# A change to a kernel

A Trainium2 kernel in Tile for eight cores. Each change is traced through the code before it is run; then its result is given, and at the end why.

## The inputs

From the reference program:

~~~python
D_MODEL = 1024
BATCH = 1
SEQ = 1024
DEPTH = 2
GRID_W = 64
CTX_LEN = 256
HEAD_DIM = 64
EPS = 1e-6
NEG_INF = -1e30
A_HEADS = 8
A_KV_HEADS = 2
A_GROUP = A_HEADS // A_KV_HEADS
A_WINDOW = 128
A_BLOCK = 128
A_WIDTH = A_HEADS * HEAD_DIM
A_KV_WIDTH = A_KV_HEADS * HEAD_DIM
ROPE_BASE = 10000.0
B_GROUPS = 4
B_WIDTH = B_GROUPS * HEAD_DIM
CONV_W = 3
R_HEADS = 4
R_WIDTH = R_HEADS * HEAD_DIM
R_CHUNK = 128
F_GROUPS = 4
F_WIDTH = F_GROUPS * HEAD_DIM
N_BRANCH = 4
IN_NAMES = ("a_q", "a_k", "a_v", "a_z", "b_u", "b_b", "b_c", "b_z", "r_q", "r_k", "r_v", "r_z", "f_u", "f_z", "merge")
IN_SIZES = (A_WIDTH, A_KV_WIDTH, A_KV_WIDTH, A_WIDTH, B_WIDTH, B_WIDTH, B_WIDTH, B_WIDTH,
            R_WIDTH, R_WIDTH, R_WIDTH, R_WIDTH, F_WIDTH, F_WIDTH, N_BRANCH * D_MODEL)
IN_WIDTH = sum(IN_SIZES)
CTX_KV_NAMES = ("a_k", "a_v", "r_k", "r_v")
kernel_name = "hybrid_gated_branch_diffusion_trunk"
_drawn_inputs = setup_float32
def setup_float32(seed: int = 0) -> dict:
    key = jax.random.key(0)
    ks = jax.random.split(key, 18)
    f32 = jnp.float32
    def nrm(k, shape, scale):
        return jax.random.normal(k, shape, f32) * scale
    decay_base = jnp.log(2.0 ** (5.0 + jnp.arange(R_HEADS, dtype=f32)) - 1.0)
    return {
        "x": nrm(ks[0], (BATCH, SEQ, D_MODEL), 1.0),
        "c": nrm(ks[1], (BATCH, D_MODEL), 1.0),
        "ctx": nrm(ks[2], (BATCH, CTX_LEN, D_MODEL), 1.0),
        "c_ctx": nrm(ks[3], (D_MODEL,), 1.0),
        "w_ada": nrm(ks[4], (DEPTH, D_MODEL, 3 * D_MODEL), 0.5 * D_MODEL ** -0.5),
        "b_ada": nrm(ks[5], (DEPTH, 3 * D_MODEL), 0.02),
        "norm_pre": 1.0 + nrm(ks[6], (DEPTH, D_MODEL), 0.05),
        "norm_post": 1.0 + nrm(ks[7], (DEPTH, D_MODEL), 0.05),
        "w_in": nrm(ks[8], (DEPTH, D_MODEL, IN_WIDTH), D_MODEL ** -0.5),
        "attn_sink": nrm(ks[9], (DEPTH, A_HEADS), 0.5),
        "conv_w": nrm(ks[10], (DEPTH, CONV_W, B_WIDTH), CONV_W ** -0.5),
        "conv_b": nrm(ks[11], (DEPTH, B_WIDTH), 0.02),
        "ret_decay": decay_base + nrm(ks[12], (DEPTH, 2, R_HEADS), 0.1),
        "w_o_attn": nrm(ks[13], (DEPTH, A_WIDTH, D_MODEL), A_WIDTH ** -0.5),
        "w_o_conv": nrm(ks[14], (DEPTH, B_WIDTH, D_MODEL), B_WIDTH ** -0.5),
        "w_o_ret": nrm(ks[15], (DEPTH, R_WIDTH, D_MODEL), R_WIDTH ** -0.5),
        "w_o_fourier": nrm(ks[16], (DEPTH, F_WIDTH, D_MODEL), F_WIDTH ** -0.5),
        "w_out": nrm(ks[17], (DEPTH, D_MODEL, D_MODEL), D_MODEL ** -0.5),
    }
def setup_float32(seed=0):
    import zlib
    import numpy as np
    out = dict(_drawn_inputs(seed))
    spreads = {}
    factors = {'norm_post': 2.73, 'attn_sink': 8.0, 'conv_b': 8.0}
    for name, (base, spread) in spreads.items():
        noise = np.random.default_rng([zlib.crc32(name.encode()), seed]).standard_normal(out[name].shape)
        drawn = base * np.exp(spread * noise) if base else spread * noise
        out[name] = __import__('jax').numpy.asarray(drawn.astype(out[name].dtype))
    for name, factor in factors.items():
        out[name] = (out[name] * factor).astype(out[name].dtype)
    return out
def setup_inputs():
    return {k: jnp.asarray(v).astype(jnp.bfloat16) for k, v in setup_float32(0).items()}
~~~

## The kernel

This version passes the check below. Parts that the changes do not touch are left out, as marked.

~~~python
import numpy as np
import ml_dtypes
import concourse.bass as bass
import concourse.tile as tile
from concourse import mybir
F32 = mybir.dt.float32
BF16 = mybir.dt.bfloat16
I32 = mybir.dt.int32
AF = mybir.ActivationFunctionType
ALU = mybir.AluOpType
AX = mybir.AxisListType
GROUPS = [list(range(8))]
RING = 8
EPS = 1e-6
BIG_NEG = -1e30
R8 = ("core_a", "core_b", "hbm")
OFF = dict(a_q=0, a_kv=512, a_z=768, b_u=1280, b_b=1536, b_c=1792, b_z=2048,
           r_q=2304, r_k=2560, r_v=2816, r_z=3072, f_u=3328, f_z=3584, merge=3840)
def input_shard_spec():
    return {
        "x": (None, R8, None),
        "ctx": (None, R8, None),
        "w_ada": (None, None, R8),
        "b_ada": (None, R8),
        "w_o_attn": (None, None, R8),
        "w_o_conv": (None, None, R8),
        "w_o_ret": (None, None, R8),
        "w_o_fourier": (None, None, R8),
    }
T1 = dict(mask=(0, 256), cos=(256, 128), sin=(384, 128), dft=(512, 2048), dftc=(2560, 128))
T1W = 2688
T2 = {}
_o = 0
for _n, _w in (("eU", 16), ("mU", 16), ("ekw", 2), ("ekc", 4), ("eD", 256), ("mD", 256),
               ("eDc", 128), ("mDc", 128), ("exi", 256), ("halo", 4)):
    T2[_n] = (_o, _w)
    _o += _w
T2W = _o
def _tables():
    t1 = np.zeros((8, 128, T1W), np.float64)
    t2 = np.zeros((8, 128, T2W), np.float64)
    p = np.arange(128)
    inv = 10000.0 ** (-np.arange(0, 32, 2) / 32.0)
# ... lines 44 to 51 left out
        row, col = n // 64, n % 64
# ... lines 53 to 73 left out
        def put(name, v):
            o, w = T2[name]
            t2[c][:, o:o + w] = np.asarray(v).reshape(-1, w) if np.ndim(v) > 1 else v
        s = np.arange(8)
        eU = np.stack([np.maximum(128 * (c - 1 - s), 0), np.maximum(128 * (s - c - 1), 0)])
        mU = np.stack([(s < c) * 1.0, (s > c) * 1.0])
# ... lines 80 to 84 left out
        mm, cc = p[:, None], p[None, :]
# ... lines 86 to 106 left out
def kernel(tc, ins, outs):
    nc = tc.nc
    t1_np, t2_np, cb_np, cf_np = _tables()
    t1_d = nc.inline_tensor(t1_np, name="tab_core_bf")
    t2_d = nc.inline_tensor(t2_np, name="tab_core_f32")
    cb_d = nc.inline_tensor(cb_np, name="tab_const_bf")
    cf_d = nc.inline_tensor(cf_np, name="tab_const_f32")
    pid = nc.partition_id()
    prev = (pid + 7) % 8
    nxt = (pid + 1) % 8
    colw = (pid + pid // 2 + (pid + 3) // 8 + ((pid + 2) // 8) * 2 + (pid + 1) // 8) * 256
    import contextlib
    with contextlib.ExitStack() as es:
        cpool = es.enter_context(tc.sbuf_pool(name="const", bufs=1))
        apool = es.enter_context(tc.sbuf_pool(name="act", bufs=1))
        wpool = es.enter_context(tc.sbuf_pool(name="wts", bufs=1))
        tpool = es.enter_context(tc.sbuf_pool(name="tmp", bufs=2))
        psum = es.enter_context(tc.psum_pool(name="ps", bufs=1))
        def pj():
            return psum.tile([128, 512], F32, name="pj", bufs=2)
        def ax(dt=F32):
            return psum.tile([128, 512 if dt == F32 else 1024], dt, name="ax" if dt == F32 else "axb", tag="ax", bufs=2)
        def sc():
            return psum.tile([128, 1024], F32, name="sc", bufs=2)
        warm = cpool.tile([128, 4], F32, name="warm")
        nc.vector.memset(warm[:], 1.0)
        nc.scalar.activation(warm[:, 1:2], warm[:, 0:1], AF.Tanh)
        cT = cpool.tile([128, 2, 8], BF16, name="cT")
        nc.sync.dma_start(out=cT[:, 0, :], in_=ins["c"][0, :].rearrange("(p j) -> p j", j=8))
        nc.sync.dma_start(out=cT[:, 1, :], in_=ins["c_ctx"][:].rearrange("(p j) -> p j", j=8))
        def ring(name):
            return wpool.tile([128, 2048], BF16, name=name, tag="ring", bufs=RING)
        def load_ada(l):
            src = ins["w_ada"][l].rearrange("(p j) c -> p j c", j=8)
            r = []
            for hf in range(2):
                t = ring("wada")[:, 0:1536].rearrange("p (j c) -> p j c", j=4)
                nc.sync.dma_start(out=t, in_=src[:, 4 * hf:4 * hf + 4, :])
                r.append(t)
            return r
        wada = [load_ada(0), None]
        xrow = apool.tile([128, 1024], BF16, name="xrow", tag="kwc")
        crow = apool.tile([32, 1024], BF16, name="crow", tag="th")
        cb = cpool.tile([128, 896], BF16, name="cb")
        nc.scalar.dma_start(out=cb[:], in_=cb_d[:, :])
        nc.scalar.dma_start(out=xrow[:], in_=ins["x"][0])
        nc.scalar.dma_start(out=crow[:], in_=ins["ctx"][0])
        def load_bada(l):
            t = tpool.tile([1, 384], BF16, name="bada", tag=("rot", "zth")[l], bufs=1)
            nc.sync.dma_start(out=t[:], in_=ins["b_ada"][l, :].unsqueeze(0))
            return t
        bada = [load_bada(0), None]
        vrow = cpool.tile([48, 128], BF16, name="vrow")
        nc.sync.dma_start(out=vrow[0:16, :], in_=ins["norm_pre"][:, :].rearrange("l (t p) -> (l t) p", p=128))
        nc.sync.dma_start(out=vrow[16:32, :], in_=ins["norm_post"][:, :].rearrange("l (t p) -> (l t) p", p=128))
        nc.sync.dma_start(out=vrow[32:44, :], in_=ins["conv_w"][:, :, :].rearrange("l w (t p) -> (l w t) p", p=128))
        nc.sync.dma_start(out=vrow[44:48, :], in_=ins["conv_b"][:, :].rearrange("l (t p) -> (l t) p", p=128))
        t1 = cpool.tile([128, T1W], BF16, name="t1")
        t2 = cpool.tile([128, T2W], F32, name="t2")
        rdec = cpool.tile([128, 16], BF16, name="rdec")
        cf = cpool.tile([128, 128], F32, name="cf")
        sinkr = cpool.tile([1, 16], BF16, name="sinkr")
        sinkc = cpool.tile([4, 2], BF16, name="sinkc")
        def load_tables1():
            nc.sync.dma_start(out=t1[:, 0:512], in_=t1_d[bass.ds(pid, 1)].squeeze(0)[:, 0:512])
            nc.sync.dma_start(out=rdec[:], in_=ins["ret_decay"][:, :, :].rearrange("l d h -> (l d h)").partition_broadcast(128))
        def load_tables2():
            nc.sync.dma_start(out=t2[:], in_=t2_d[bass.ds(pid, 1)].squeeze(0))
            nc.sync.dma_start(out=cf[:], in_=cf_d[:, 128:256])
        def load_tables3():
            nc.sync.dma_start(out=sinkr[:], in_=ins["attn_sink"][:, :].rearrange("l h -> (l h)").unsqueeze(0))
            for b in range(2):
                nc.sync.dma_start(out=sinkc[2 * b:2 * b + 2, :], in_=ins["attn_sink"][0, :].rearrange("(g u b) -> b u g", u=2, b=2)[b])
            nc.sync.dma_start(out=t1[:, 512:T1W], in_=t1_d[bass.ds(pid, 1)].squeeze(0)[:, 512:T1W])
        ident = cb[:, 0:128]
        cd_t, sd_t = cb[:, 128:256], cb[:, 256:384]
        bones_b = cb[:, 384:512]
# ... lines 184 to 187 left out
        onesrow = cpool.tile([1, 128], BF16, name="onesrow")
        nc.vector.memset(onesrow[:], 1.0)
        def t1s(name):
            o, w = T1[name]
            return t1[:, o:o + w]
        def t2s(name):
            o, w = T2[name]
            return t2[:, o:o + w]
        def wchunk(l, off):
            t = ring("wc")[:].rearrange("p (k c) -> p k c", k=8)
            nc.sync.dma_start(out=t, in_=ins["w_in"][l].rearrange("(k p) c -> p k c", p=128)[:, :, bass.ds(off, 256)])
            return t
        W = [dict() for _ in range(2)]
        def load_weights(l):
            w = W[l]
            for n in ("a_kv", "r_k", "r_v", "f_u"):
                w[n] = wchunk(l, OFF[n])
            if l == 0:
                load_tables1()
            for n in ("b_u", "b_c"):
                w[n] = wchunk(l, OFF[n])
            if l == 0:
                load_tables2()
            w["r_q"] = wchunk(l, OFF["r_q"])
            w["col"] = wchunk(l, colw)
            if l == 0:
                load_tables3()
            wm = [ring("wm")[:].rearrange("p (k i c) -> p k i c", k=8, i=2) for _ in range(2)]
            src = ins["w_in"][l].rearrange("(k p) c -> p k c", p=128)
            for i in range(4):
                nc.sync.dma_start(out=wm[i // 2][:, :, i % 2, :], in_=src[:, :, bass.ds(pid * 128 + (OFF["merge"] + 1024 * i), 128)])
            w["m"] = wm
            if l == 0:
                wada[1] = load_ada(1)
            wo = wpool.tile([128, 10, 128], BF16, name="wo", bufs=1)
            for n, o, m in (("w_o_attn", 0, 4), ("w_o_conv", 4, 2), ("w_o_ret", 6, 2), ("w_o_fourier", 8, 2)):
                nc.sync.dma_start(out=wo[:, o:o + m, :], in_=ins[n][l].rearrange("(t p) c -> p t c", p=128))
            w["o"] = wo
            w["out"] = []
            for j in range(4):
                t = ring("wout")[:].rearrange("p (k c) -> p k c", k=2)
                nc.sync.dma_start(out=t, in_=ins["w_out"][l].rearrange("(k p) c -> p k c", p=128)[:, 2 * j:2 * j + 2, :])
                w["out"].append(t)
        load_weights(0)
        cf32 = cpool.tile([128, 16], F32, name="cf32")
        cth = cpool.tile([128, 16], F32, name="cth")
        csil = cpool.tile([128, 2, 8], BF16, name="csil")
# ... lines 235 to 238 left out
        with tc.issue_after(cth_i.ins):
            nc.scalar.activation(warm[:, 2:3], warm[:, 0:1], AF.Sqrt)
        modc = cpool.tile([128, 2, 24, 2], F32, name="modc")
        modin = cpool.tile([128, 2, 6], F32, name="modin")
        modr = [cpool.tile([128, 8, 6], F32, name=f"modr{l}") for l in range(2)]
        def buffers_a(l):
            n = 160 if l == 0 else 128
            b = dict(hTall=apool.tile([128, 8, 8 * n], BF16, name="hTall", tag="big"),
                     r2=apool.tile([128, 8, 2 * n], BF16, name="r2"),
                     g1ca=apool.tile([128, 8, 264], BF16, name="g1ca"),
                     g1xa=apool.tile([128, 8, 768], BF16, name="g1xa"))
            if l == 0:
                b["mod0"] = modr[0]
            return b
        def buffers_b(l):
            n = 160 if l == 0 else 128
            b = dict(ysB=apool.tile([128, 8, 6 * n], BF16, name="ysB"),
                     ysA=apool.tile([128, 8, 4 * n], BF16, name="ysA", tag="g1xa"),
                     tot0=apool.tile([128, 8, 64], BF16, name="tot0"),
                     tot64=apool.tile([128, 8, 64], BF16, name="tot64"))
            if l == 0:
                b["mod1"] = modr[1]
                b["tot128"] = apool.tile([128, 8, 32], BF16, name="tot128")
            return b
        class Exchange:
            def __init__(self, outs_):
                self.b = outs_
                self.es = contextlib.ExitStack()
                self.cc = self.es.enter_context(tc.collective(replica_groups=GROUPS, shared_outs=[t[:] for t in outs_.values()], sems=len(outs_)))
                self.n = 0
            def send(self, name, src, **kw):
                t = self.b[name]
                sem = self.cc.sems[self.n]
                self.n += 1
                inc = self.cc.remote_dma_broadcast_einops(t[:], src, remote_sem=sem, **(kw or dict(repeat="R p f -> S p R f" if len(src.shape) == 2 else "R p k f -> S p R (k f)")))
                self.cc.wait_inc(sem, inc, acquire=[t[:]])
                return t
            def close(self):
                self.es.close()
        X = Exchange(buffers_a(0))
        def ada(l):
            ps = ax()
            for t in range(3):
                for j in range(8):
                    nc.tensor.matmul(ps[:, 2 * t:2 * t + 2], lhsT=wada[l][j // 4][:, j % 4, t * 128:(t + 1) * 128], rhs=csil[:, :, j],
                                     start=(j == 0), stop=False)
                nc.tensor.matmul(ps[:, 2 * t:2 * t + 2], lhsT=bada[l][:, t * 128:(t + 1) * 128], rhs=onesrow[:, 0:2],
                                 start=False, stop=True)
            nc.vector.tensor_copy(out=modin[:, l], in_=ps[:, 0:6])
            X.send(f"mod{l}", modin[:, l])
        vps = ax(BF16)
        nc.tensor.transpose(vps[:, 0:48], vrow[:], ident[0:48, 0:48])
        vcol = cpool.tile([128, 48], F32, name="vcol")
        nc.vector.tensor_copy(out=vcol[:], in_=vps[:, 0:48])
        ada(0)
        xT = apool.tile([128, 8, 160], F32, name="xT", bufs=1)
        xps = ax(BF16)
        for t in range(8):
            nc.tensor.transpose(xps[:, t * 128:(t + 1) * 128], xrow[:, t * 128:(t + 1) * 128], ident)
        nc.vector.tensor_copy(out=xT[:, :, 0:128], in_=xps[:].rearrange("p (t n) -> p t n", t=8))
        cps = ax(BF16)
        for t in range(8):
            nc.tensor.transpose(cps[:, t * 32:(t + 1) * 32], crow[:, t * 128:(t + 1) * 128], ident[0:32, 0:32])
        nc.vector.tensor_copy(out=xT[:, :, 128:160], in_=cps[:, 0:256].rearrange("p (t n) -> p t n", t=8))
        smod = cpool.tile([128, 2, 8, 2], F32, name="smod")
        gmod = cpool.tile([128, 2, 8, 2], F32, name="gmod")
        def mods(l):
            nc.vector.tensor_copy(out=modc[:, l].rearrange("p g c -> p (g c)"), in_=modr[l][:].rearrange("p r f -> p (r f)"))
            nc.vector.scalar_tensor_tensor(out=smod[:, l], in0=modc[:, l, 8:16, :], scalar=1.0,
                                           in1=vcol[:, l * 8:l * 8 + 8].unsqueeze(2).to_broadcast([128, 8, 2]),
                                           op0=ALU.add, op1=ALU.mult)
            nc.vector.tensor_tensor(out=gmod[:, l], in0=modc[:, l, 16:24, :],
                                    in1=vcol[:, 16 + l * 8:16 + l * 8 + 8].unsqueeze(2).to_broadcast([128, 8, 2]), op=ALU.mult)
        mods(0)
        lgB = cpool.tile([128, 16], F32, name="lgB")
        tA = cpool.tile([128, 16], F32, name="tA")
        tB = cpool.tile([128, 16], F32, name="tB")
        lgP = cpool.tile([128, 2, 2, 2], F32, name="lgP")
        lgBv = lgB[:].rearrange("p (l d h) -> p l d h", l=2, d=2)
        sm = cpool.tile([128, 2, 56], F32, name="sm")
        wU = sm[:, :, 0:32].rearrange("p l (s a d) -> p l s a d", s=8, a=2)
        wkw = sm[:, :, 32:40].rearrange("p l (d h) -> p l d h", d=2)
        wkc = sm[:, :, 40:56].rearrange("p l (d k h) -> p l d k h", d=2, k=2)
        XI = cpool.tile([128, 2, 2, 2, 128], BF16, name="XI")
        DT = cpool.tile([128, 2, 4, 128], BF16, name="DT")
        DTc = cpool.tile([128, 4, 64], BF16, name="DTc")
        def decay_logs():
            nc.vector.tensor_scalar(out=tA[:], in0=rdec[:], scalar1=-1.0, scalar2=None, op0=ALU.mult)
            nc.vector.tensor_tensor(out=tA[:], in0=tA[:], in1=rdec[:], op=ALU.min)
            nc.scalar.activation(tB[:], tA[:], AF.Exp)
            nc.scalar.activation(tB[:], tB[:], AF.Ln, bias=1.0)
            nc.vector.tensor_scalar(out=tA[:], in0=rdec[:], scalar1=0.0, scalar2=None, op0=ALU.min)
            nc.vector.tensor_tensor(out=lgB[:], in0=tA[:], in1=tB[:], op=ALU.subtract)
            lv = lgB[:].rearrange("p (l d a b) -> p l d a b", l=2, d=2, a=2)
            for l in range(2):
                for b in range(2):
                    nc.vector.tensor_copy(out=lgP[b * 64:(b + 1) * 64, l], in_=lv[b * 64:(b + 1) * 64, l, :, :, b])
        def decay_small(l):
            eU = t2s("eU").rearrange("p (d s) -> p d s", d=2)
            mU = t2s("mU").rearrange("p (d s) -> p d s", d=2)
            ekc = t2s("ekc").rearrange("p (d k) -> p d k", d=2)
            for d in range(2):
                nc.vector.tensor_tensor(out=wU[:, l, :, :, d], in0=eU[:, d, :].unsqueeze(2).to_broadcast([128, 8, 2]),
# ... lines 342 to 344 left out
            nc.vector.tensor_tensor(out=wkw[:, l], in0=t2s("ekw").unsqueeze(2).to_broadcast([128, 2, 4]), in1=lgBv[:, l], op=ALU.mult)
# ... lines 346 to 349 left out
        def decay_big(l):
# ... lines 351 to 356 left out
            ed = apool.tile([128, 2, 4, 128], F32, name="ed", tag=("th", "Uw")[l])
# ... lines 358 to 362 left out
            if l == 0:
                edc = apool.tile([128, 2, 4, 64], F32, name="edc", tag="Uw")
# ... lines 365 to 371 left out
        def rstd_from(ps_ap, shape, eps, name):
            v = tpool.tile(shape, F32, name=name + "v", tag="rsv", bufs=1)
            y = tpool.tile(shape, F32, name=name + "y", tag="rsy", bufs=1)
            t = tpool.tile(shape, F32, name=name + "t", tag="rst", bufs=1)
# ... lines 376 to 380 left out
            for _ in range(3):
                nc.vector.tensor_tensor(out=t[:], in0=y[:], in1=y[:], op=ALU.mult)
                nc.vector.scalar_tensor_tensor(out=t[:], in0=t[:], scalar=-0.5, in1=v[:], op0=ALU.mult, op1=ALU.mult)
                nc.vector.scalar_tensor_tensor(out=y[:], in0=t[:], scalar=1.5, in1=y[:], op0=ALU.add, op1=ALU.mult)
            return y
        def rstd_sqrt(ms_ap, n, eps, name):
            y = tpool.tile([128, 160], F32, name=name, tag="rsq", bufs=2)
            nc.scalar.activation(y[:, 0:n], ms_ap, AF.Sqrt, bias=epsc[eps])
            nc.vector.reciprocal(out=y[:, 0:n], in_=y[:, 0:n])
            return y
        epsc = {}
        for ec, ev in enumerate((EPS, 16 * EPS)):
            e_t = cpool.tile([128, 1], F32, name=f"eps{ec}")
            nc.vector.memset(e_t[:], ev)
            epsc[ev] = e_t[:]
        def ms_matmul(sq, n):
            ms = ax()
            for t in range(8):
                nc.tensor.matmul(ms[:, 0:n], lhsT=ones_b, rhs=sq[:, t, 0:n], start=(t == 0), stop=(t == 7))
            return ms[:, 0:n]
        def new_sq():
            return apool.tile([128, 8, 160], BF16, name="sq", tag="ctall", bufs=1)
        SHUF = [(i + 16) % 32 for i in range(32)]
        def rope(dsts, src, T):
            rot = tpool.tile([128, 6, 128], BF16, name="rot", bufs=1)
            m1 = tpool.tile([128, 6, 128], BF16, name="rm1", bufs=1)
            nc.vector.stream_shuffle(out=rot[:, 0:T], in_=src, mask=SHUF)
            nc.vector.tensor_tensor(out=m1[:, 0:T], in0=src, in1=t1s("cos").unsqueeze(1).to_broadcast([128, T, 128]), op=ALU.mult)
            nc.vector.tensor_tensor(out=rot[:, 0:T], in0=rot[:, 0:T], in1=t1s("sin").unsqueeze(1).to_broadcast([128, T, 128]), op=ALU.mult)
            for dst, a, b in dsts:
                nc.vector.tensor_tensor(out=dst, in0=m1[:, a:b], in1=rot[:, a:b], op=ALU.add)
        for l in range(2):
            upd = l == 0
            NR = 160 if upd else 128
            w = W[l]
            if l == 0:
                sq = new_sq()
                for hf in range(2):
                    sl = slice(4 * hf, 4 * hf + 4)
                    nc.scalar.activation(sq[:, sl], xT[:, sl], AF.Square)
            rs = rstd_sqrt(ms_matmul(sq, 160), 160, EPS, "pre")
            hT = apool.tile([128, 8, 160], BF16, name="hT", bufs=1)
            xn = apool.tile([128, 8, 160], F32, name="xn", tag="Uw", bufs=1)
            for hf in range(2):
                sl = slice(4 * hf, 4 * hf + 4)
                nc.vector.tensor_tensor(out=xn[:, sl], in0=xT[:, sl], in1=rs[:].unsqueeze(1).to_broadcast([128, 4, 160]), op=ALU.mult)
            tmpc = tpool.tile([128, 8, 32], F32, name="tmpc", bufs=1)
            nc.vector.tensor_tensor(out=tmpc[:], in0=xn[:, :, 128:160], in1=smod[:, l, :, 1:2].to_broadcast([128, 8, 32]), op=ALU.mult)
            nc.vector.tensor_tensor(out=hT[:, :, 128:160], in0=tmpc[:], in1=modc[:, l, 0:8, 1:2].to_broadcast([128, 8, 32]), op=ALU.add)
            for t in range(8):
                if t % 3 != 2:
                    h_i = nc.scalar.activation(hT[:, t, 0:128], xn[:, t, 0:128], AF.Identity, scale=smod[:, l, t, 0:1], bias=modc[:, l, t, 0:1])
                else:
                    nc.vector.tensor_scalar(out=hT[:, t, 0:128], in0=xn[:, t, 0:128], scalar1=smod[:, l, t, 0:1],
                                            scalar2=modc[:, l, t, 0:1], op0=ALU.mult, op1=ALU.add)
            with tc.issue_after(h_i.ins):
                nc.scalar.activation(warm[:, 1:2], warm[:, 0:1], AF.Exp)
            hTall = X.send("hTall", hT[:, :, 0:NR])
            def proj(wt, n=NR):
                ps = pj()
                for c in range(2):
                    for k in range(8):
                        nc.tensor.matmul(ps[:, c * n:(c + 1) * n], lhsT=wt[:, k, c * 128:(c + 1) * 128], rhs=hT[:, k, 0:n], start=(k == 0), stop=(k == 7))
                return ps[:, 0:2 * n].rearrange("p (c n) -> p c n", c=2)
            NT = 8 if upd else 6
            g1c = apool.tile([128, 264], BF16, name="g1c")
            ctv = g1c[:, 0:256].rearrange("p (y n) -> p y n", y=8)
            kr_in = apool.tile([128, 5, 128], BF16, name="kr_in")
            avr = apool.tile([128, 128], BF16, name="avr")
# ... lines 450 to 457 left out
            rvT = apool.tile([128, 2, 128], BF16, name="rvT")
# ... lines 459 to 461 left out
            fuT = apool.tile([128, 2, 128], BF16, name="fuT")
# ... lines 463 to 466 left out
            bu = apool.tile([128, 2, 160], BF16, name="bu")
            ps = proj(w["b_u"])
            nc.scalar.copy(bu[:, :, 0:NR], ps)
            cu = apool.tile([128, 2, 130], F32, name="cu")
            cuc = apool.tile([128, 2, 34], F32, name="cuc")
# ... lines 472 to 486 left out
            g1x = apool.tile([128, 768], BF16, name="g1x")
            rkT = apool.tile([128, 2, 128], BF16, name="rkT")
# ... lines 489 to 492 left out
            rkr = apool.tile([128, 256], BF16, name="rkr")
            rvr = apool.tile([128, 256], BF16, name="rvr")
# ... lines 495 to 497 left out
            kw = apool.tile([128, 2, 256], BF16, name="kw")
# ... lines 499 to 509 left out
            nc.vector.tensor_copy(out=uv[64:128], in_=upv[64:128, :, 64:128])
            g1xa = X.send("g1xa", g1x[:])
            ps = proj(w["r_q"])
            nc.scalar.copy(kr_in[:, 3:5, :], ps[:, :, 0:128])
            rqc = apool.tile([128, 2, 32], BF16, name="rqc")
            if upd:
                nc.vector.tensor_copy(out=rqc[:], in_=ps[:, :, 128:160])
            q_ro = apool.tile([128, 6, 128], BF16, name="q_ro")
            rope([(q_ro[:, 4:6], 0, 2)], kr_in[:, 3:5], 2)
            hav = hTall[:].rearrange("p s (k n) -> p s k n", k=8)
            p2 = apool.tile([128, 8, 2, NR], BF16, name="p2", tag="Uw")
            chunks = [(0, 64), (64, 64)] + ([(128, 32)] if upd else [])
            for ci, (r0, wd) in enumerate(chunks):
                for c in range(2):
                    ps = pj()
                    for k in range(8):
                        nc.tensor.matmul(ps[:, 0:8 * wd], lhsT=w["col"][:, k, c * 128:(c + 1) * 128], rhs=hav[:, :, k, r0:r0 + wd],
                                         start=(k == 0), stop=(k == 7))
                    pv = ps[:, 0:8 * wd].rearrange("p (s n) -> p s n", s=8)
                    if c == 0:
                        nc.scalar.copy(p2[:, :, c, r0:r0 + wd], pv)
                    else:
                        nc.vector.tensor_copy(out=p2[:, :, c, r0:r0 + wd], in_=pv)
            r2 = X.send("r2", p2[:].rearrange("p s c n -> p s (c n)"), rearrange="R p S f -> S p R f")
            r2v = r2[:].rearrange("p r (c n) -> p (r c) n", c=2)
            rope([(q_ro[:, 0:4], 0, 4)], r2v[:, 0:4, 0:128], 4)
            qc = r2v[:, 0:4, 128:160] if upd else None
            bb = r2v[:, 8:10]
            ys = apool.tile([128, 10, 160], BF16, name="ys")
            zs = apool.tile([128, 10, 160], BF16, name="zs")
            for a, b, o in ((10, 16, 4), (4, 8, 0)):
                n = b - a
                th_ = tpool.tile([128, 6, 160], BF16, name="zth", bufs=1)
# ... lines 543 to 550 left out
            cv = apool.tile([128, 2, 160], F32, name="cv", tag="yr")
# ... lines 552 to 564 left out
            def ctxT(y, kt):
                return ctall[:, y, kt * 128:(kt + 1) * 128]
            ctall = apool.tile([128, 8, 256], BF16, name="ctall")
            nc.vector.tensor_copy(out=ctall[:, 0:NT].rearrange("p y (s n) -> p y s n", s=8),
                                  in_=g1ca[:, :, 0:NT * 32].rearrange("p s (y n) -> p y s n", y=NT))
            kall = apool.tile([128, 640], BF16, name="kall")
            ksw = apool.tile([128, 640], BF16, name="ksw")
            vall = apool.tile([128, 5, 128], BF16, name="vall")
# ... lines 573 to 577 left out
            rkc = apool.tile([128, 2, 256], BF16, name="rkc")
            rvc = apool.tile([128, 2, 256], BF16, name="rvc")
# ... lines 580 to 598 left out
            kwc = apool.tile([128, 2, 2, 256], BF16, name="kwc")
            for d in range(2):
                for kt in range(2):
                    nc.gpsimd.tensor_tensor(out=kwc[:, d, kt].rearrange("p (h e) -> p h e", h=4),
                                            in0=rkc[:, kt].rearrange("p (h e) -> p h e", h=4),
                                            in1=wkc[:, l, d, kt, :].unsqueeze(2).to_broadcast([128, 4, 64]), op=ALU.mult)
            Uw = apool.tile([128, 9, 256], BF16, name="Uw")
            nc.gpsimd.tensor_tensor(out=Uw[:, 0:8].rearrange("p s (a e) -> p s a e", a=4),
                                    in0=g1xa[:, :, 512:768].rearrange("p s (a e) -> p s a e", a=4),
                                    in1=wU[:, l].rearrange("p s a d -> p s (a d)").unsqueeze(3).to_broadcast([128, 8, 4, 64]), op=ALU.mult)
            cp = ax()
            for a in range(2):
                for d in range(2):
# ... lines 612 to 621 left out
            Rt = apool.tile([128, 2, 2, 64], BF16, name="Rt")
            nc.scalar.copy(Rt[:].rearrange("p a d e -> p (a d e)"), rp[:, 0:256])
            qxi = apool.tile([128, 2, 2, 128], BF16, name="qxi")
            for d in range(2):
                nc.vector.tensor_tensor(out=qxi[:, d], in0=q_ro[:, 4:6], in1=XI[:, l, d], op=ALU.mult)
            sT = apool.tile([128, 4, 128], BF16, name="sT")
            sTv = sT[:].rearrange("p (a b) n -> p a b n", a=2)
            DTv = DT[:, l].rearrange("p (a b) n -> p a b n", a=2)
            for b in range(2):
                P = slice(b * 64, (b + 1) * 64)
# ... lines 632 to 635 left out
            if upd:
                sTc = apool.tile([128, 4, 64], BF16, name="sTc")
                sTcv = sTc[:].rearrange("p (a b) n -> p a b n", a=2)
                DTcv = DTc[:].rearrange("p (a b) n -> p a b n", a=2)
                for b in range(2):
                    P = slice(b * 64, (b + 1) * 64)
# ... lines 642 to 649 left out
            for h in range(4):
                a, b = h // 2, h % 2
                P = slice(b * 64, (b + 1) * 64)
# ... lines 653 to 659 left out
            yr = apool.tile([128, 2, 160], F32, name="yr")
# ... lines 661 to 666 left out
            y2 = apool.tile([128, 2, 160], BF16, name="y2")
# ... lines 668 to 681 left out
            PQ = apool.tile([128, 2, 256], BF16, name="PQ")
            nc.scalar.copy(PQ[:], fp[:].rearrange("p (c n) -> p c n", c=2))
            if upd:
                fuc = apool.tile([128, 2, 256], BF16, name="fuc")
# ... lines 686 to 696 left out
                PQc = apool.tile([128, 2, 64], BF16, name="PQc")
# ... lines 698 to 708 left out
            X = Exchange(buffers_b(l))
            ysB = X.send("ysB", ys[:, 4:10, 0:NR])
            def softmax_T(s_ps, n, kts, dst):
                nm = tpool.tile([128, 1], F32, name="nm", bufs=4)
                nc.vector.tensor_reduce(out=nm[:], in_=s_ps, op=ALU.max, axis=AX.X, negate=True)
                p = tpool.tile([128, 641], BF16, name="p", bufs=2)
                ss = tpool.tile([128, 1], F32, name="ss", bufs=4)
                nc.scalar.activation(p[:, 0:n], s_ps, AF.Exp, bias=nm[:], accum_out=ss[:])
                nc.vector.reciprocal(out=ss[:], in_=ss[:])
                pn = tpool.tile([128, 256], BF16, name="pn", bufs=1)
# ... lines 719 to 723 left out
            if upd:
                qcc = apool.tile([128, 4, 32], BF16, name="qcc")
                nc.gpsimd.tensor_copy(out=qcc[:], in_=qc)
                oc = ax()
                for g in range(2):
                    P = slice(g * 64, (g + 1) * 64)
                    s_ps = sc()
                    for b in range(2):
                        B = slice(b * 64, (b + 1) * 64)
# ... lines 733 to 736 left out
                    pTc = tpool.tile([128, 5, 128], BF16, name="pT", bufs=2)
# ... lines 738 to 744 left out
            for t in range(4):
                orw = tpool.tile([128, 128], BF16, name="orw", bufs=2)
                for b in range(2):
                    h = 2 * t + b
                    g = h // 4
                    B = slice(b * 64, (b + 1) * 64)
                    G = slice(g * 64, (g + 1) * 64)
# ... lines 752 to 757 left out
                    nm = tpool.tile([128, 1], F32, name="nm", bufs=4)
                    nc.vector.tensor_reduce(out=nm[:], in_=s_ps[:, 0:641], op=ALU.max, axis=AX.X, negate=True)
                    p = tpool.tile([128, 641], BF16, name="p", bufs=2)
                    ss = tpool.tile([128, 1], F32, name="ss", bufs=4)
# ... lines 762 to 765 left out
                    pT = tpool.tile([128, 5, 128], BF16, name="pT", bufs=2)
# ... lines 767 to 775 left out
                    nc.vector.tensor_scalar(out=orw[:, B], in0=o_ps[:, 0:64], scalar1=ss[:], scalar2=None, op0=ALU.mult)
                ot = ax(BF16)
                nc.tensor.transpose(ot[:, 0:128], orw[:], ident)
                nc.vector.tensor_tensor(out=ys[:, t, 0:128], in0=ot[:, 0:128], in1=zs[:, t, 0:128], op=ALU.mult)
            ysA = X.send("ysA", ys[:, 0:4, 0:NR])
            if l == 0:
                bada[1] = load_bada(1)
                ada(1)
                mods(1)
                with tc.issue_after(h_i.ins):
                    decay_small(1)
            th = apool.tile([128, 4, 1280], BF16, name="th", tag="th")
# ... lines 788 to 803 left out
            totT = apool.tile([128, 8, 160], BF16, name="totT")
            def branch(i, lo, hi, r0, wd, c0, dst):
                n = 8 * wd
                ps = pj()
                for t in range(lo, hi):
                    src = yav[:, :, t, r0:r0 + wd] if t < 4 else ybv[:, :, t - 4, r0:r0 + wd]
                    nc.tensor.matmul(ps[:, 0:n], lhsT=w["o"][:, t, :], rhs=src, start=(t == lo), stop=(t == hi - 1))
                nc.vector.scalar_tensor_tensor(out=dst, in0=th[:, i, c0:c0 + n], scalar=1.0, in1=ps[:, 0:n], op0=ALU.add, op1=ALU.mult)
# ... lines 812 to 817 left out
            for (r0, wd), c0 in zip(chunks, cols):
                n = 8 * wd
                branch(0, 0, 4, r0, wd, c0, th[:, 0, c0:c0 + n])
                tot = tpool.tile([128, 512], BF16, name="tot", bufs=2)
# ... lines 822 to 825 left out
            if upd:
                X = Exchange(buffers_a(1))
            else:
                X = Exchange(dict(oall=apool.tile([128, 8, 1024], BF16, name="oall", tag="big")))
            s_i = nc.scalar.activation(warm[:, 3:4], totT[:, 0, 0:1], AF.Sqrt, scale=0.0, bias=1.0)
            if l == 0:
                load_weights(1)
            sq = new_sq()
            yg = apool.tile([128, 8, 160], F32, name="yg", tag="Uw", bufs=1)
            for t0, tn in ((0, 3), (3, 3), (6, 2)):
# ... lines 836 to 856 left out
            else:
                xo = apool.tile([128, 8, 128], BF16, name="xo", tag="kw")
# ... lines 859 to 865 left out
        orow = apool.tile([128, 1024], BF16, name="orow", tag="kwc")
# ... lines 867 to 875 left out
~~~

## The check

Each version is built for the chip and then run in the instruction-level simulator with its race detector on. The run must end, and the outputs must be finite and agree with the reference within bounds. A version can fail by a data race, a semaphore race, a deadlock, NaN or inf, wrong values, a read of memory that it has not written, or a refusal by the build. The simulator fills memory that was never written with NaN and refuses most reads of bytes that still belong to an earlier tile. Tile gives a tile its slot at its first write; tiles of one tag take their slots in the order in which the code first writes them, while other ready work may be reordered; a deadlock over slots is found when the kernel is built.

## Change 1, to the kernel above

~~~diff
--- before.py
+++ after.py
@@ -31,11 +31,12 @@
 T1W = 2688
 T2 = {}
 _o = 0
-for _n, _w in (("eU", 16), ("mU", 16), ("ekw", 2), ("ekc", 4), ("eD", 256), ("mD", 256),
-               ("eDc", 128), ("mDc", 128), ("exi", 256), ("halo", 4)):
+for _n, _w in (("eU", 16), ("mU", 16), ("ekw", 2), ("ekc", 4), ("halo", 4), ("eD", 256), ("mD", 256),
+               ("eDc", 128), ("mDc", 128), ("exi", 256)):
     T2[_n] = (_o, _w)
     _o += _w
 T2W = _o
+T2S = 42
 def _tables():
     t1 = np.zeros((8, 128, T1W), np.float64)
     t2 = np.zeros((8, 128, T2W), np.float64)
@@ -144,6 +145,8 @@
                 nc.sync.dma_start(out=t, in_=src[:, 4 * hf:4 * hf + 4, :])
                 r.append(t)
             return r
+        rdec = cpool.tile([128, 16], BF16, name="rdec")
+        nc.sync.dma_start(out=rdec[:], in_=ins["ret_decay"][:, :, :].rearrange("l d h -> (l d h)").partition_broadcast(128))
         wada = [load_ada(0), None]
         xrow = apool.tile([128, 1024], BF16, name="xrow", tag="kwc")
         crow = apool.tile([32, 1024], BF16, name="crow", tag="th")
@@ -156,28 +159,31 @@
             nc.sync.dma_start(out=t[:], in_=ins["b_ada"][l, :].unsqueeze(0))
             return t
         bada = [load_bada(0), None]
+        def pace(dma, trigger):
+            tc.add_manual_dep(dma.ins, trigger.ins.name, mybir.DependencyInfo(mybir.DependencyClass.Sync, mybir.DependencyReason.DATA),
+                              reason="weights behind the exchange")
         vrow = cpool.tile([48, 128], BF16, name="vrow")
-        nc.sync.dma_start(out=vrow[0:16, :], in_=ins["norm_pre"][:, :].rearrange("l (t p) -> (l t) p", p=128))
+        nc.scalar.dma_start(out=vrow[0:16, :], in_=ins["norm_pre"][:, :].rearrange("l (t p) -> (l t) p", p=128))
         nc.sync.dma_start(out=vrow[16:32, :], in_=ins["norm_post"][:, :].rearrange("l (t p) -> (l t) p", p=128))
         nc.sync.dma_start(out=vrow[32:44, :], in_=ins["conv_w"][:, :, :].rearrange("l w (t p) -> (l w t) p", p=128))
         nc.sync.dma_start(out=vrow[44:48, :], in_=ins["conv_b"][:, :].rearrange("l (t p) -> (l t) p", p=128))
         t1 = cpool.tile([128, T1W], BF16, name="t1")
         t2 = cpool.tile([128, T2W], F32, name="t2")
-        rdec = cpool.tile([128, 16], BF16, name="rdec")
         cf = cpool.tile([128, 128], F32, name="cf")
         sinkr = cpool.tile([1, 16], BF16, name="sinkr")
         sinkc = cpool.tile([4, 2], BF16, name="sinkc")
+        nc.sync.dma_start(out=t2[:, 0:T2S], in_=t2_d[bass.ds(pid, 1)].squeeze(0)[:, 0:T2S])
         def load_tables1():
             nc.sync.dma_start(out=t1[:, 0:512], in_=t1_d[bass.ds(pid, 1)].squeeze(0)[:, 0:512])
-            nc.sync.dma_start(out=rdec[:], in_=ins["ret_decay"][:, :, :].rearrange("l d h -> (l d h)").partition_broadcast(128))
         def load_tables2():
-            nc.sync.dma_start(out=t2[:], in_=t2_d[bass.ds(pid, 1)].squeeze(0))
+            r = nc.sync.dma_start(out=t2[:, T2S:T2W], in_=t2_d[bass.ds(pid, 1)].squeeze(0)[:, T2S:T2W])
             nc.sync.dma_start(out=cf[:], in_=cf_d[:, 128:256])
-        def load_tables3():
             nc.sync.dma_start(out=sinkr[:], in_=ins["attn_sink"][:, :].rearrange("l h -> (l h)").unsqueeze(0))
             for b in range(2):
                 nc.sync.dma_start(out=sinkc[2 * b:2 * b + 2, :], in_=ins["attn_sink"][0, :].rearrange("(g u b) -> b u g", u=2, b=2)[b])
-            nc.sync.dma_start(out=t1[:, 512:T1W], in_=t1_d[bass.ds(pid, 1)].squeeze(0)[:, 512:T1W])
+            return r
+        def load_tables3():
+            return nc.sync.dma_start(out=t1[:, 512:T1W], in_=t1_d[bass.ds(pid, 1)].squeeze(0)[:, 512:T1W])
         ident = cb[:, 0:128]
         cd_t, sd_t = cb[:, 128:256], cb[:, 256:384]
         bones_b = cb[:, 384:512]
@@ -195,30 +201,27 @@
             return t2[:, o:o + w]
         def wchunk(l, off):
             t = ring("wc")[:].rearrange("p (k c) -> p k c", k=8)
-            nc.sync.dma_start(out=t, in_=ins["w_in"][l].rearrange("(k p) c -> p k c", p=128)[:, :, bass.ds(off, 256)])
-            return t
+            d = nc.sync.dma_start(out=t, in_=ins["w_in"][l].rearrange("(k p) c -> p k c", p=128)[:, :, bass.ds(off, 256)])
+            return t, d
         W = [dict() for _ in range(2)]
-        def load_weights(l):
+        P1 = ("a_kv", "r_k", "r_v", "f_u", "b_u", "b_c", "r_q")
+        def load_p1(l, names):
+            first = None
+            for n in names:
+                W[l][n], d = wchunk(l, colw if n == "col" else OFF[n])
+                first = first or d
+            return first
+        def load_wm(l, j):
+            t = ring("wm")[:].rearrange("p (k i c) -> p k i c", k=8, i=2)
+            src = ins["w_in"][l].rearrange("(k p) c -> p k c", p=128)
+            first = None
+            for i in range(2):
+                d = nc.sync.dma_start(out=t[:, :, i, :], in_=src[:, :, bass.ds(pid * 128 + (OFF["merge"] + 1024 * (2 * j + i)), 128)])
+                first = first or d
+            W[l].setdefault("m", []).append(t)
+            return first
+        def load_out(l):
             w = W[l]
-            for n in ("a_kv", "r_k", "r_v", "f_u"):
-                w[n] = wchunk(l, OFF[n])
-            if l == 0:
-                load_tables1()
-            for n in ("b_u", "b_c"):
-                w[n] = wchunk(l, OFF[n])
-            if l == 0:
-                load_tables2()
-            w["r_q"] = wchunk(l, OFF["r_q"])
-            w["col"] = wchunk(l, colw)
-            if l == 0:
-                load_tables3()
-            wm = [ring("wm")[:].rearrange("p (k i c) -> p k i c", k=8, i=2) for _ in range(2)]
-            src = ins["w_in"][l].rearrange("(k p) c -> p k c", p=128)
-            for i in range(4):
-                nc.sync.dma_start(out=wm[i // 2][:, :, i % 2, :], in_=src[:, :, bass.ds(pid * 128 + (OFF["merge"] + 1024 * i), 128)])
-            w["m"] = wm
-            if l == 0:
-                wada[1] = load_ada(1)
             wo = wpool.tile([128, 10, 128], BF16, name="wo", bufs=1)
             for n, o, m in (("w_o_attn", 0, 4), ("w_o_conv", 4, 2), ("w_o_ret", 6, 2), ("w_o_fourier", 8, 2)):
                 nc.sync.dma_start(out=wo[:, o:o + m, :], in_=ins[n][l].rearrange("(t p) c -> p t c", p=128))
@@ -228,7 +231,7 @@
                 t = ring("wout")[:].rearrange("p (k c) -> p k c", k=2)
                 nc.sync.dma_start(out=t, in_=ins["w_out"][l].rearrange("(k p) c -> p k c", p=128)[:, 2 * j:2 * j + 2, :])
                 w["out"].append(t)
-        load_weights(0)
+        load_p1(0, P1[0:2])
         cf32 = cpool.tile([128, 16], F32, name="cf32")
         cth = cpool.tile([128, 16], F32, name="cth")
         csil = cpool.tile([128, 2, 8], BF16, name="csil")
@@ -236,8 +239,19 @@
         nc.vector.tensor_scalar(out=cf32[:], in0=cT[:].rearrange("p a j -> p (a j)"), scalar1=0.5, scalar2=None, op0=ALU.mult)
         nc.vector.scalar_tensor_tensor(out=csil[:].rearrange("p a j -> p (a j)"), in0=cth[:], scalar=1.0, in1=cf32[:],
                                        op0=ALU.add, op1=ALU.mult)
+        lgB = cpool.tile([128, 16], F32, name="lgB")
+        tA = cpool.tile([128, 16], F32, name="tA")
+        tB = cpool.tile([128, 16], F32, name="tB")
+        nc.vector.tensor_scalar(out=tA[:], in0=rdec[:], scalar1=-1.0, scalar2=None, op0=ALU.mult)
+        nc.vector.tensor_tensor(out=tA[:], in0=tA[:], in1=rdec[:], op=ALU.min)
         with tc.issue_after(cth_i.ins):
+            ex_i = nc.scalar.activation(tB[:], tA[:], AF.Exp)
+        with tc.issue_after(ex_i.ins):
+            ln_i = nc.scalar.activation(tB[:], tB[:], AF.Ln, bias=1.0)
+        with tc.issue_after(ln_i.ins):
             nc.scalar.activation(warm[:, 2:3], warm[:, 0:1], AF.Sqrt)
+        nc.vector.tensor_scalar(out=tA[:], in0=rdec[:], scalar1=0.0, scalar2=None, op0=ALU.min)
+        nc.vector.tensor_tensor(out=lgB[:], in0=tA[:], in1=tB[:], op=ALU.subtract)
         modc = cpool.tile([128, 2, 24, 2], F32, name="modc")
         modin = cpool.tile([128, 2, 6], F32, name="modin")
         modr = [cpool.tile([128, 8, 6], F32, name=f"modr{l}") for l in range(2)]
@@ -286,20 +300,26 @@
                                  start=False, stop=True)
             nc.vector.tensor_copy(out=modin[:, l], in_=ps[:, 0:6])
             X.send(f"mod{l}", modin[:, l])
+        xT = apool.tile([128, 8, 160], F32, name="xT", bufs=1)
+        xps = ax(BF16)
+        for t in range(8):
+            nc.tensor.transpose(xps[:, t * 128:(t + 1) * 128], xrow[:, t * 128:(t + 1) * 128], ident)
+        sq = apool.tile([128, 8, 160], BF16, name="sq", tag="ctall")
+        nc.scalar.activation(sq[:, :, 0:128], xps[:].rearrange("p (t n) -> p t n", t=8), AF.Square)
+        nc.vector.tensor_copy(out=xT[:, :, 0:128], in_=xps[:].rearrange("p (t n) -> p t n", t=8))
+        cps = ax(BF16)
+        for t in range(8):
+            nc.tensor.transpose(cps[:, t * 32:(t + 1) * 32], crow[:, t * 128:(t + 1) * 128], ident[0:32, 0:32])
+        nc.vector.tensor_copy(out=xT[:, :, 128:160], in_=cps[:, 0:256].rearrange("p (t n) -> p t n", t=8))
+        nc.scalar.activation(sq[:, :, 128:160], cps[:, 0:256].rearrange("p (t n) -> p t n", t=8), AF.Square)
         vps = ax(BF16)
         nc.tensor.transpose(vps[:, 0:48], vrow[:], ident[0:48, 0:48])
         vcol = cpool.tile([128, 48], F32, name="vcol")
         nc.vector.tensor_copy(out=vcol[:], in_=vps[:, 0:48])
         ada(0)
-        xT = apool.tile([128, 8, 160], F32, name="xT", bufs=1)
-        xps = ax(BF16)
-        for t in range(8):
-            nc.tensor.transpose(xps[:, t * 128:(t + 1) * 128], xrow[:, t * 128:(t + 1) * 128], ident)
-        nc.vector.tensor_copy(out=xT[:, :, 0:128], in_=xps[:].rearrange("p (t n) -> p t n", t=8))
-        cps = ax(BF16)
-        for t in range(8):
-            nc.tensor.transpose(cps[:, t * 32:(t + 1) * 32], crow[:, t * 128:(t + 1) * 128], ident[0:32, 0:32])
-        nc.vector.tensor_copy(out=xT[:, :, 128:160], in_=cps[:, 0:256].rearrange("p (t n) -> p t n", t=8))
+        pace(load_p1(0, P1[2:4]), X.cc.last_trigger)
+        load_tables1()
+        load_p1(0, P1[4:] + ("col",))
         smod = cpool.tile([128, 2, 8, 2], F32, name="smod")
         gmod = cpool.tile([128, 2, 8, 2], F32, name="gmod")
         def mods(l):
@@ -310,9 +330,6 @@
             nc.vector.tensor_tensor(out=gmod[:, l], in0=modc[:, l, 16:24, :],
                                     in1=vcol[:, 16 + l * 8:16 + l * 8 + 8].unsqueeze(2).to_broadcast([128, 8, 2]), op=ALU.mult)
         mods(0)
-        lgB = cpool.tile([128, 16], F32, name="lgB")
-        tA = cpool.tile([128, 16], F32, name="tA")
-        tB = cpool.tile([128, 16], F32, name="tB")
         lgP = cpool.tile([128, 2, 2, 2], F32, name="lgP")
         lgBv = lgB[:].rearrange("p (l d h) -> p l d h", l=2, d=2)
         sm = cpool.tile([128, 2, 56], F32, name="sm")
@@ -323,12 +340,6 @@
         DT = cpool.tile([128, 2, 4, 128], BF16, name="DT")
         DTc = cpool.tile([128, 4, 64], BF16, name="DTc")
         def decay_logs():
-            nc.vector.tensor_scalar(out=tA[:], in0=rdec[:], scalar1=-1.0, scalar2=None, op0=ALU.mult)
-            nc.vector.tensor_tensor(out=tA[:], in0=tA[:], in1=rdec[:], op=ALU.min)
-            nc.scalar.activation(tB[:], tA[:], AF.Exp)
-            nc.scalar.activation(tB[:], tB[:], AF.Ln, bias=1.0)
-            nc.vector.tensor_scalar(out=tA[:], in0=rdec[:], scalar1=0.0, scalar2=None, op0=ALU.min)
-            nc.vector.tensor_tensor(out=lgB[:], in0=tA[:], in1=tB[:], op=ALU.subtract)
             lv = lgB[:].rearrange("p (l d a b) -> p l d a b", l=2, d=2, a=2)
             for l in range(2):
                 for b in range(2):
@@ -378,7 +389,7 @@
                                     op0=ALU.logical_shift_right)
             nc.vector.tensor_scalar(out=y[:].bitcast(I32), in0=t[:].bitcast(I32), scalar1=-1.0, scalar2=float(0x5F3759DF),
                                     op0=ALU.mult, op1=ALU.add)
-            for _ in range(3):
+            for _ in range(2):
                 nc.vector.tensor_tensor(out=t[:], in0=y[:], in1=y[:], op=ALU.mult)
                 nc.vector.scalar_tensor_tensor(out=t[:], in0=t[:], scalar=-0.5, in1=v[:], op0=ALU.mult, op1=ALU.mult)
                 nc.vector.scalar_tensor_tensor(out=y[:], in0=t[:], scalar=1.5, in1=y[:], op0=ALU.add, op1=ALU.mult)
@@ -413,11 +424,6 @@
             upd = l == 0
             NR = 160 if upd else 128
             w = W[l]
-            if l == 0:
-                sq = new_sq()
-                for hf in range(2):
-                    sl = slice(4 * hf, 4 * hf + 4)
-                    nc.scalar.activation(sq[:, sl], xT[:, sl], AF.Square)
             rs = rstd_sqrt(ms_matmul(sq, 160), 160, EPS, "pre")
             hT = apool.tile([128, 8, 160], BF16, name="hT", bufs=1)
             xn = apool.tile([128, 8, 160], F32, name="xn", tag="Uw", bufs=1)
@@ -436,6 +442,8 @@
             with tc.issue_after(h_i.ins):
                 nc.scalar.activation(warm[:, 1:2], warm[:, 0:1], AF.Exp)
             hTall = X.send("hTall", hT[:, :, 0:NR])
+            if l == 0:
+                pace(load_tables2(), X.cc.last_trigger)
             def proj(wt, n=NR):
                 ps = pj()
                 for c in range(2):
@@ -509,6 +517,9 @@
             nc.scalar.copy(uv[0:64], upv[0:64, :, 0:64])
             nc.vector.tensor_copy(out=uv[64:128], in_=upv[64:128, :, 64:128])
             g1xa = X.send("g1xa", g1x[:])
+            if l == 0:
+                pace(load_tables3(), X.cc.last_trigger)
+            pace(load_wm(l, 0), X.cc.last_trigger)
             ps = proj(w["r_q"])
             nc.scalar.copy(kr_in[:, 3:5, :], ps[:, :, 0:128])
             rqc = apool.tile([128, 2, 32], BF16, name="rqc")
@@ -531,6 +542,13 @@
                     else:
                         nc.vector.tensor_copy(out=p2[:, :, c, r0:r0 + wd], in_=pv)
             r2 = X.send("r2", p2[:].rearrange("p s c n -> p s (c n)"), rearrange="R p S f -> S p R f")
+            pace(load_wm(l, 1), X.cc.last_trigger)
+            if l == 0:
+                wada[1] = load_ada(1)
+                bada[1] = load_bada(1)
+            load_out(l)
+            if l == 0:
+                load_p1(1, P1 + ("col",))
             r2v = r2[:].rearrange("p r (c n) -> p (r c) n", c=2)
             rope([(q_ro[:, 0:4], 0, 4)], r2v[:, 0:4, 0:128], 4)
             qc = r2v[:, 0:4, 128:160] if upd else None
@@ -603,9 +621,10 @@
                                             in0=rkc[:, kt].rearrange("p (h e) -> p h e", h=4),
                                             in1=wkc[:, l, d, kt, :].unsqueeze(2).to_broadcast([128, 4, 64]), op=ALU.mult)
             Uw = apool.tile([128, 9, 256], BF16, name="Uw")
-            nc.gpsimd.tensor_tensor(out=Uw[:, 0:8].rearrange("p s (a e) -> p s a e", a=4),
-                                    in0=g1xa[:, :, 512:768].rearrange("p s (a e) -> p s a e", a=4),
-                                    in1=wU[:, l].rearrange("p s a d -> p s (a d)").unsqueeze(3).to_broadcast([128, 8, 4, 64]), op=ALU.mult)
+            for eng, a, b in ((nc.vector, 0, 5), (nc.gpsimd, 5, 8)):
+                eng.tensor_tensor(out=Uw[:, a:b].rearrange("p s (a e) -> p s a e", a=4),
+                                  in0=g1xa[:, a:b, 512:768].rearrange("p s (a e) -> p s a e", a=4),
+                                  in1=wU[:, l, a:b].rearrange("p s a d -> p s (a d)").unsqueeze(3).to_broadcast([128, b - a, 4, 64]), op=ALU.mult)
             cp = ax()
             for a in range(2):
                 for d in range(2):
@@ -779,7 +798,6 @@
                 nc.vector.tensor_tensor(out=ys[:, t, 0:128], in0=ot[:, 0:128], in1=zs[:, t, 0:128], op=ALU.mult)
             ysA = X.send("ysA", ys[:, 0:4, 0:NR])
             if l == 0:
-                bada[1] = load_bada(1)
                 ada(1)
                 mods(1)
                 with tc.issue_after(h_i.ins):
@@ -828,8 +846,6 @@
             else:
                 X = Exchange(dict(oall=apool.tile([128, 8, 1024], BF16, name="oall", tag="big")))
             s_i = nc.scalar.activation(warm[:, 3:4], totT[:, 0, 0:1], AF.Sqrt, scale=0.0, bias=1.0)
-            if l == 0:
-                load_weights(1)
             sq = new_sq()
             yg = apool.tile([128, 8, 160], F32, name="yg", tag="Uw", bufs=1)
             for t0, tn in ((0, 3), (3, 3), (6, 2)):
~~~

### Trace

1. The hunks, in diff order.
 - T2: "halo" moves ahead of "eD"; `T2S = 42`.
 - `rdec` is allocated and loaded before `load_ada(0)`.
 - `pace` is added; the `norm_pre` load moves to the scalar queue.
 - `t2[:, 0:42]` loads early; the rest, `cf`, `sinkr` and `sinkc` load in `load_tables2`; `t1[:, 512:]` in `load_tables3`.
 - `load_weights` splits into `load_p1`, `load_wm`, `load_out` (tags `ring`, `wo`).
 - The decay logs move up with Exp, Ln, Sqrt chained on the scalar engine.
 - `xT`, `sq` (tag `ctall`) and `cps` come before `vps` and `ada(0)`; Square reads PSUM.
 - The Newton loop drops from 3 trips to 2.
 - Weight loads are paced after `mod0`, `hTall`, `g1xa` and `r2`; `bada[1]` loads early.
 - `Uw` is split between vector and gpsimd.

2. T2 columns: 16+16+2+4+4 = 42, so `T2S` covers eU, mU, ekw, ekc, halo. The remainder is 256+256+128+128+256 = 1024, and T2W = 1066 as before. `put` and `t2s` both look offsets up by name. The two DMAs cover 0:42 and 42:1066 without overlap. This closes.

3. Does every weight name have a writer before its reader? For layer 0, a_kv and r_k come from `load_p1(0, P1[0:2])`, r_v and f_u from the paced call, b_u, b_c, r_q and col from `P1[4:] + ("col",)`. `load_p1` stores `W[l][n], d = wchunk(...)`. "m" is appended in order j = 0, 1 by `load_wm`; "o" and "out" come from `load_out`, where `w["out"] = []` remains in context. `wada[1]` and `bada[1]` are assigned before `ada(1)`. `t1[:, 0:512]` holds mask, cos and half of... mask 0:256, cos 256:384, sin 384:512; rope has them. dft (512 onward) is loaded after `g1xa`; its readers lie later. `cf`, `sinkr` and `sinkc` load after `hTall`. Are any of these read earlier in program order? `decay_big` reads eD and exi and its call site is not printed, nor are lines 450 to 509 wholly. The halo is already loaded by then. The calls to `decay_small(0)` and `decay_big` sit in omitted ranges, so their position against `load_tables2` is not visible.

4. Could `decay_big(0)` be called before `load_tables2()`? The definition ends at about line 371 and line numbers 372 onward are printed as `rstd_from`, with no call between `decay_logs` and the loop in the printed lines. The omitted stretches 235-238, 346-371 and 376-380 lie inside definitions or are earlier. Calls must therefore be inside the layer loop, at 450 or later, after the `hTall` send where `load_tables2` stands, or at 365-371 directly after the body. The latter range also closes the `if l == 0` part of `decay_big`, so it cannot be excluded from print alone. The tables are needed only under `t2s`, and the diff's context gives no call there.

5. Ring slots, RING = 8, in first-write order:
 - 1-2 wada(0); 3-4 a_kv, r_k; 5-6 r_v, f_u; 7-8 b_u, b_c.
 - 9 r_q takes wada(0)a, 10 col takes wada(0)b; freed by `ada(0)`, traced earlier.
 - 11 wm0 takes a_kv, 12 wm1 takes r_k: `proj` reads of both precede.
 - 13-14 wada(1) take r_v, f_u; 15-18 wout take b_u, b_c, r_q, col.
 - 19-25 layer 1's a_kv, r_k, r_v, f_u, b_u, b_c, r_q and 26 col take wm0, wm1, wada(1)a, wada(1)b, wout0 to wout3.

6. Does this order make a cycle? a_kv(1) waits for wm0's last read, which is in the `th` part of layer 0. If the sync queue kept code order, it would then stall on it. What sync-queue work stands behind it that layer 0 needs before `th`? `bada[1]` was moved ahead of it, `load_out(0)` too, and `load_tables3` is earlier. The wout slots wait for `r_q` and `col` projections, complete by `r2`. wada(1)'s readers are `ada(1)`, after `ysA`. wout readers follow `totT`. No printed sync DMA of layer 0 sits behind the a_kv(1) load except final output stores, which come later still. The exchange sends go through `tc.collective`; the queue they use is not printed, but in the passing code `load_weights(1)` likewise waited on wout(0) while output-side work proceeded. There the sends of `Exchange(buffers_a(1))` followed loads that waited on wout reads preceding them, a weaker case. Here sends `ysB`, `ysA` and `mod1` follow a load waiting on `th`, which itself follows `ysA`. If sends were in the sync queue in program order this would block. Tile's scheduler orders by priority and readiness, and slot-blocked loads are emitted after release, so ready sends may be issued ahead.

7. `bada[1]` now loads with tag "zth" before `th_` (also "zth", bufs=1). Its reader is `ada(1)`, after `ysA`. Tags in first-write order: bada1, then `th_` in the `for a, b, o in ((10, 16, 4), (4, 8, 0))` loop with the same tag name "zth". The `th_` tile takes its name as the default tag, so it shares the one slot. The first `th_` write needs bada[1] released, which needs `ada(1)`'s three bias matmuls done. What does `ada(1)` need? Data from `wada[1]`, `csil` and `bada[1]`, an `ax` PSUM slot, and then `X.send("mod1")`.

8. Does `ada(1)` depend on `th_`? Its PSUM tile is tag `ax`, bufs=2, and the tag's first writes follow code order. Between `th_` and `ada(1)` the code takes `cp = ax()`, `oc = ax()`, and `ot = ax(BF16)` four times. So `ada(1)`'s `ps` can take a slot only after these are written and released. `ot` is released by `out=ys[:, t, 0:128], in0=ot[:, 0:128], in1=zs[:, t, 0:128]`, reading `zs`, which is built in the loop around `th_` (lines 543 to 550, not printed, but `th_` for `(4, 8, 0)` is the gate at offset 0, filling zs[:, 0:4]). The chain is: `th_` waits for bada[1]'s slot; that waits for `ada(1)`'s reads; they wait for an `ax` slot behind `ot`; `ot`'s release waits for `zs`, which needs `th_`. That is a cycle. In the old code bada[1] was loaded after `ysA`, hence after both `th_` tiles, and the chain ran one way.

9. Does any line break it? Tag choice `("rot", "zth")[l]` is unchanged, giving "zth" for l = 1; `th_` has `bufs=1` and no other tag; `load_bada(1)` writes by DMA with only `ins["b_ada"]` as source, and code order places it before `th_`. Even without the tag order of `ax`, reordering cannot let `th_` go first, as tiles of one tag are first written in code order.

10. Remaining places. rdec's early readers follow its DMA. `sq`, tag `ctall`, is written by Square from PSUM into SBUF on ScalarE, which is legal; the l = 1 `sq` still comes from `new_sq()`. VectorE and GpSimd write disjoint slices 0:5 and 5:8 of `Uw`, with `wU[:, l, a:b]` sliced on s. GpSimd's operands are SBUF. Two Newton trips still give roughly 5e-6 relative error, small against BF16 outputs.

11. Forecast: the `zth` cycle is met on every schedule at slot allocation, when the kernel is built. The queue question of step 6 and the unseen call sites of step 4 are weaker. The version should fail as a deadlock.

Verdict before the run: it deadlocks (chance of passing: 4 in 100).

### Result

The version deadlocked.

~~~text
concourse.bass_interp.DeadlockException: Deadlock detected!
Tile wo_1764 (needed by I-1765, InstDMACopy from kernel.py::227) is waiting for a slot of tag 'wo' (without tag= or offset=, a tile's tag is its name) of pool 'wts' (bufs=1); all of that tag's slots are held by wo_577.
Tile ysA_855 (needed by I-859, InstRemoteDMABroadcastHostgenTriggerAnt from kernel.py::281) is waiting for a slot of tag 'g1xa' of pool 'act' (bufs=1); all of that tag's slots are held by g1xa_176.
Tile zth_614 (needed by I-615, InstActivation from kernel.py::561) is waiting for a slot of tag 'zth' (without tag= or offset=, a tile's tag is its name) of pool 'tmp' (bufs=1); all of that tag's slots are held by bada_575.
Tile pn_897 (needed by I-898, InstTensorScalarPtr from kernel.py::738) is waiting for a slot of tag 'pn' (without tag= or offset=, a tile's tag is its name) of pool 'tmp' (bufs=1); all of that tag's slots are held by pn_876.
Tile p_943 (needed by I-945, InstActivation from kernel.py::781) is waiting for a slot of tag 'p' (without tag= or offset=, a tile's tag is its name) of pool 'tmp' (bufs=2); all of that tag's slots are held by p_893, p_917.
Tile sc_992 (needed by I-993, InstMatmult from kernel.py::773) is waiting for a slot of tag 'sc' (without tag= or offset=, a tile's tag is its name) of pool 'ps' (bufs=2); all of that tag's slots are held by sc_936, sc_966.
Tile yr_786 (needed by I-787, InstTensorCopy from kernel.py::680) is waiting for a slot of tag 'yr' (without tag= or offset=, a tile's tag is its name) of pool 'act' (bufs=1); all of that tag's slots are held by cv_624.
Tile wc_594 (needed by I-595, InstDMACopy from kernel.py::204) is waiting for a slot of tag 'ring' of pool 'wts' (bufs=8); all of that tag's slots are held by wada_571, wada_573, wc_590, wc_592, wout_582, wout_584, wout_586, wout_588.
If the tiles on a line above must be live at the same time, raise bufs= for their tag or give some of them another tag.
[cut]
~~~

## Trying a fix

Steps 7 and 8 found it: zth_614, needed by I-615, waits for bada_575, the load the change put after the r2 send. Moving that load back behind ysA puts both th_ tiles first and adds no SBUF, as a private tag would. The message is cut.

~~~diff
--- before.py
+++ after.py
@@ -546,5 +546,4 @@
             if l == 0:
                 wada[1] = load_ada(1)
-                bada[1] = load_bada(1)
             load_out(l)
             if l == 0:
@@ -799,4 +798,5 @@
             ysA = X.send("ysA", ys[:, 0:4, 0:NR])
             if l == 0:
+                bada[1] = load_bada(1)
                 ada(1)
                 mods(1)
~~~

Tag zth again takes both th_ tiles of layer 0, then bada[1], then layer 1's, as in the passing kernel. The ring stays at 26 tiles for layer 0 and the prefetch; its waits for wada(1) and wout point to work that needs no later ring tile. No space is added. Risks are the queue order of the bias load behind prefetched weights, and left-out decay calls that may precede load_tables2. Both seem small. Chance of passing: 85 in 100.

The patched version passed the check.

The run confirms that with the bias load behind `ysA` the kernel builds and passes in the simulator; the patched version was not run on a chip. It does not test the queue-order and decay-call risks apart, and the decay one was a guess at left-out lines. The patch cures the fault and gives up only the early load of `bada[1]`. A tag of its own in `load_bada` is another place, for more SBUF.

## Why change 1 failed

Tiles of one tag are first written in code order, so a load placed earlier also takes its slot earlier. Here `bufs=1` and `tag=("rot", "zth")[l]` give the bias row of layer 1 and `th_` one slot between them. Before the change the load stood behind the `ysA` send, after both `th_` tiles, so every wait for that slot pointed backwards. The closing edge through `ax` and `zs` remains likely, as it rests on left-out lines.

On a chip. The build stops while the instructions are being ordered, so no program exists and nothing reaches a chip.

The trace in hindsight. The forecast was right. Steps 7 to 9 decided it. Step 8's link from `th_` to `zs` rested on left-out lines, which it said.

Step 3's broken-off "mask, cos and half of" is false, and the same sentence corrects it: `t1[:, 0:512]` holds mask, cos and sin whole.

Step 8 overstates in "only after these are written and released": tag `ax` has two slots, so one earlier tile may still hold the other when `ps` takes its own. The chain stands, because at least three of the four `ot` tiles must be released first, and their reader needs `zs`.

Step 6's doubt, sends behind layer 1's weight loads, is settled for the check by the patched version: it keeps `load_p1(1, P1 + ("col",))` in the same place. Its "which itself follows `ysA`" holds for code order only: the message's `ring` line has no `wm` tile left and has `wc_590` and `wc_592`, layer 1's first two chunks, in slots while `ysA_855` still waits. Step 4's doubt about tables is settled likewise.

To carry over. When a load is moved earlier, look up its tile's tag and `bufs`, and check whether another tile of that tag, formerly first written before it, now stands between its first write and its last read. It deadlocks when the tag has no slot left for that other tile and the last read needs that tile's work.
